# PSUM bank assignment for transposes and attention output, and per-step issue order, in both attention mixers

A Trainium2 kernel in raw Bass, reviewed for correctness before it was run.

## The reference

~~~python
import jax, jax.numpy as jnp
from jax import lax
import numpy as np
D_MODEL = 1024
BATCH = 1
SEQ = 1024
DEPTH = 2
CHUNK = 64
HEAD_DIM = 64
N_MIXERS = 2
SWA_Q_HEADS = 16
SWA_KV_HEADS = 4
SWA_WINDOW = 128
SWA_WIN_CHUNKS = SWA_WINDOW // CHUNK
FOX_HEADS = 16
FOX_QBLOCK = 128
D_FF = -(-8 * D_MODEL // (3 * 256)) * 256
ROPE_THETA = 10000.0
RMS_EPS = 1e-6
NEG_INF = -1e30
N_A_LAYERS = (DEPTH + 1) // 2
N_B_LAYERS = DEPTH // 2
kernel_name = "hybrid_swa_sink_fox_trunk"
def _rmsnorm(x, g):
    xf = x.astype(jnp.float32)
    y = xf * lax.rsqrt(jnp.mean(xf * xf, axis=-1, keepdims=True) + RMS_EPS)
    return (y * g.astype(jnp.float32)).astype(x.dtype)
def _rope_tables(seq_len):
    half = HEAD_DIM // 2
    inv_freq = ROPE_THETA ** (-jnp.arange(half, dtype=jnp.float32) / half)
    ang = jnp.arange(seq_len, dtype=jnp.float32)[:, None] * inv_freq[None, :]
    return jnp.cos(ang), jnp.sin(ang)
def _rope(t, cos, sin):
    half = HEAD_DIM // 2
    tf = t.astype(jnp.float32)
    t1, t2 = tf[..., :half], tf[..., half:]
    c = cos[None, :, None, :]
    s = sin[None, :, None, :]
    return jnp.concatenate([t1 * c - t2 * s, t2 * c + t1 * s], axis=-1).astype(t.dtype)
def _chunk_band(t, n_back):
    pad = ((0, 0),) * (t.ndim - 2)
    parts = []
    for p in range(n_back, 0, -1):
        parts.append(jnp.pad(t, ((0, 0), (p, 0)) + pad)[:, :-p])
    parts.append(t)
    return jnp.concatenate(parts, axis=2)
def _swa_sink_mixer(h, w_in, sinks, w_out, cos, sin):
    B, S, _ = h.shape
    nc = S // CHUNK
    G = SWA_Q_HEADS // SWA_KV_HEADS
    n_back = SWA_WIN_CHUNKS - 1
    qkv = h @ w_in
    q, k, v = jnp.split(qkv, [SWA_Q_HEADS * HEAD_DIM, (SWA_Q_HEADS + SWA_KV_HEADS) * HEAD_DIM], axis=-1)
    q = _rope(q.reshape(B, S, SWA_Q_HEADS, HEAD_DIM), cos, sin)
    k = _rope(k.reshape(B, S, SWA_KV_HEADS, HEAD_DIM), cos, sin)
    v = v.reshape(B, S, SWA_KV_HEADS, HEAD_DIM)
    q = q.reshape(B, nc, CHUNK, SWA_KV_HEADS, G, HEAD_DIM)
    kb = _chunk_band(k.reshape(B, nc, CHUNK, SWA_KV_HEADS, HEAD_DIM), n_back)
    vb = _chunk_band(v.reshape(B, nc, CHUNK, SWA_KV_HEADS, HEAD_DIM), n_back)
    logits = jnp.einsum('bcqhgd,bckhd->bchgqk', q, kb,
                        preferred_element_type=jnp.float32) * (HEAD_DIM ** -0.5)
    back = n_back - jnp.arange(SWA_WIN_CHUNKS * CHUNK) // CHUNK
    valid = jnp.arange(nc)[:, None] >= back[None, :]
    logits = jnp.where(valid[None, :, None, None, None, :], logits, NEG_INF)
    sink = jnp.broadcast_to(sinks.astype(jnp.float32).reshape(1, 1, SWA_KV_HEADS, G, 1, 1),
                            logits.shape[:-1] + (1,))
    probs = jax.nn.softmax(jnp.concatenate([logits, sink], axis=-1), axis=-1)[..., :-1]
    o = jnp.einsum('bchgqk,bckhd->bcqhgd', probs.astype(vb.dtype), vb)
    return o.reshape(B, S, SWA_Q_HEADS * HEAD_DIM) @ w_out
def _fox_mixer(h, w_in, f_bias, w_out):
    B, S, _ = h.shape
    HD = FOX_HEADS * HEAD_DIM
    nq = S // FOX_QBLOCK
    proj = h @ w_in
    q, k, v, f_logit = jnp.split(proj, [HD, 2 * HD, 3 * HD], axis=-1)
    q = q.reshape(B, S, FOX_HEADS, HEAD_DIM)
    k = k.reshape(B, S, FOX_HEADS, HEAD_DIM)
    v = v.reshape(B, S, FOX_HEADS, HEAD_DIM)
    log_f = jax.nn.log_sigmoid(f_logit.astype(jnp.float32) + f_bias.astype(jnp.float32))
    cum = jnp.cumsum(log_f, axis=1)
    cum_k = cum.transpose(0, 2, 1)
    q_blocks = q.reshape(B, nq, FOX_QBLOCK, FOX_HEADS, HEAD_DIM).transpose(1, 0, 2, 3, 4)
    c_blocks = cum.reshape(B, nq, FOX_QBLOCK, FOX_HEADS).transpose(1, 0, 3, 2)
    k_pos = jnp.arange(S)
    scale = HEAD_DIM ** -0.5
    def block(args):
        qb, cb, i = args
        s = jnp.einsum('bqhd,bkhd->bhqk', qb, k, preferred_element_type=jnp.float32) * scale
        s = s + cb[..., None] - cum_k[:, :, None, :]
        q_pos = i * FOX_QBLOCK + jnp.arange(FOX_QBLOCK)
        s = jnp.where((k_pos[None, :] <= q_pos[:, None])[None, None], s, NEG_INF)
        p = jax.nn.softmax(s, axis=-1)
        return jnp.einsum('bhqk,bkhd->bqhd', p.astype(v.dtype), v)
    o = lax.map(block, (q_blocks, c_blocks, jnp.arange(nq)))
    o = o.transpose(1, 0, 2, 3, 4).reshape(B, S, HD)
    return o @ w_out
def _swiglu(h, w_gate_up, w_down):
    gu = h @ w_gate_up
    g, u = jnp.split(gu, 2, axis=-1)
    return (jax.nn.silu(g) * u) @ w_down
def setup_inputs(seed: int = 0) -> dict:
    key = jax.random.key(seed)
    ks = jax.random.split(key, 16)
    f32 = jnp.float32
    D = D_MODEL
    swa_in_w = (SWA_Q_HEADS + 2 * SWA_KV_HEADS) * HEAD_DIM
    fox_in_w = 3 * FOX_HEADS * HEAD_DIM + FOX_HEADS
    x = jax.random.normal(ks[0], (BATCH, SEQ, D), f32)
    norm_mix = 1.0 + 0.05 * jax.random.normal(ks[1], (DEPTH, D), f32)
    norm_ffn = 1.0 + 0.05 * jax.random.normal(ks[2], (DEPTH, D), f32)
    swa_w_in = jax.random.normal(ks[3], (N_A_LAYERS, D, swa_in_w), f32) * D ** -0.5
    swa_sinks = jax.random.normal(ks[4], (N_A_LAYERS, SWA_Q_HEADS), f32)
    swa_w_out = jax.random.normal(ks[5], (N_A_LAYERS, SWA_Q_HEADS * HEAD_DIM, D), f32) * (SWA_Q_HEADS * HEAD_DIM) ** -0.5
    fox_w_in = jax.random.normal(ks[6], (N_B_LAYERS, D, fox_in_w), f32) * D ** -0.5
    fox_f_bias = (jnp.linspace(1.0, 6.0, FOX_HEADS, dtype=f32)[None, :]
                  + 0.1 * jax.random.normal(ks[7], (N_B_LAYERS, FOX_HEADS), f32))
    fox_w_out = jax.random.normal(ks[8], (N_B_LAYERS, FOX_HEADS * HEAD_DIM, D), f32) * (FOX_HEADS * HEAD_DIM) ** -0.5
    ffn_w_gate_up = jax.random.normal(ks[9], (DEPTH, D, 2 * D_FF), f32) * D ** -0.5
    ffn_w_down = jax.random.normal(ks[10], (DEPTH, D_FF, D), f32) * D_FF ** -0.5
    norm_final = 1.0 + 0.05 * jax.random.normal(ks[11], (D,), f32)
    return {"x": x, "norm_mix": norm_mix, "norm_ffn": norm_ffn,
            "swa_w_in": swa_w_in, "swa_sinks": swa_sinks, "swa_w_out": swa_w_out,
            "fox_w_in": fox_w_in, "fox_f_bias": fox_f_bias, "fox_w_out": fox_w_out,
            "ffn_w_gate_up": ffn_w_gate_up, "ffn_w_down": ffn_w_down,
            "norm_final": norm_final}
def reference(x, norm_mix, norm_ffn, swa_w_in, swa_sinks, swa_w_out,
              fox_w_in, fox_f_bias, fox_w_out, ffn_w_gate_up, ffn_w_down, norm_final):
    cos, sin = _rope_tables(x.shape[1])
    for i in range(DEPTH):
        h = _rmsnorm(x, norm_mix[i])
        j = i // N_MIXERS
        if i % N_MIXERS == 0:
            mix = _swa_sink_mixer(h, swa_w_in[j], swa_sinks[j], swa_w_out[j], cos, sin)
        else:
            mix = _fox_mixer(h, fox_w_in[j], fox_f_bias[j], fox_w_out[j])
        x = x + mix.astype(x.dtype)
        h = _rmsnorm(x, norm_ffn[i])
        x = x + _swiglu(h, ffn_w_gate_up[i], ffn_w_down[i]).astype(x.dtype)
    return _rmsnorm(x, norm_final)
_drawn_inputs = setup_inputs
def setup_inputs(seed=0):
    import zlib
    import numpy as np
    out = dict(_drawn_inputs(seed))
    spreads = {}
    factors = {'swa_sinks': 8.0}
    for name, (base, spread) in spreads.items():
        noise = np.random.default_rng([zlib.crc32(name.encode()), seed]).standard_normal(out[name].shape)
        drawn = base * np.exp(spread * noise) if base else spread * noise
        out[name] = __import__('jax').numpy.asarray(drawn.astype(out[name].dtype))
    for name, factor in factors.items():
        out[name] = (out[name] * factor).astype(out[name].dtype)
    return out
~~~

## The kernel before

This version passed the check below.

Parts that the change does not touch are left out, as marked.

~~~python
import numpy as np
from contextlib import ExitStack
import concourse.bass as bass
from concourse import mybir
FP32 = mybir.dt.float32
F32R = mybir.dt.float32r
BF16 = mybir.dt.bfloat16
ALU = mybir.AluOpType
ACT = mybir.ActivationFunctionType
AX = mybir.AxisListType
P = 128
SEQ = 1024
D = 1024
KD = D // P
TT = SEQ // P
HALF = SEQ // 2
HD = 64
CHUNK = 64
SWA_Q, SWA_KV = 16, 4
GQ = SWA_Q // SWA_KV
FOX_H = 16
D_FF = 2816
FT = D_FF // P
FF_GROUPS = (8, 7, 7)
SWA_IN = (SWA_Q + 2 * SWA_KV) * HD // P
FOX_IN = 3 * FOX_H * HD // P
EPS = 1e-6
SCALE = HD ** -0.5
BIG = 1e30
def trunk(nc, x, norm_mix, norm_ffn, swa_w_in, swa_sinks, swa_w_out, fox_w_in, fox_f_bias, fox_w_out,
          w_gate_up, w_down, norm_final, rope, masks, out):
    ctx = ExitStack()
    with ctx:
# ... lines 34 to 105 left out
        psum = nc.alloc_psum_tensor("psum", [P, 8 * HALF], FP32)
        bank = [psum[:, i * HALF:(i + 1) * HALF] for i in range(8)]
        x_scr = nc.dram_tensor("x_scr", [P, KD, SEQ], FP32).ap()
        swa_qkv = nc.dram_tensor("swa_qkv", [SWA_IN * P, SEQ], FP32).ap()
        fox_qkv = nc.dram_tensor("fox_qkv", [FOX_IN * P, SEQ], FP32).ap()
        cum_scr = nc.dram_tensor("cum_scr", [FOX_H, SEQ], FP32).ap()
        def sem(name):
            return ctx.enter_context(nc.semaphore(name))
# ... lines 114 to 159 left out
        C_F0 = C_O0 + KD
        C_A1 = C_F0 + 2 * FT + KD * len(FF_GROUPS)
        C_O1 = C_A1 + FOX_IN
        C_F1 = C_O1 + KD
        C_END = C_F1 + 2 * FT + KD * len(FF_GROUPS)
        def wait(eng, s, value):
            if not (isinstance(value, int) and value <= 0):
                eng.wait_ge(s, value)
        def ff_phases(c0):
            c, t, found = c0, 0, []
            for n in FF_GROUPS:
                found.append((c, c + 2 * n, t, n))
                c, t = c + 2 * n + KD, t + n
            return found
        def half(h):
            return slice(h * HALF, (h + 1) * HALF)
        def apart(eng):
            eng.nop(nofuse=True)
        block = ctx.enter_context(nc.Block())
        class Attention:
            def __init__(self, name):
# ... lines 181 to 187 left out
                self.max_done = sem(f"{name}_max_done")
                self.exp_done = sem(f"{name}_exp_done")
                self.sum_done = sem(f"{name}_sum_done")
                self.inv_done = sem(f"{name}_inv_done")
                self.norm_done = sem(f"{name}_norm_done")
                self.t_done = sem(f"{name}_t_done")
                self.ph_done = sem(f"{name}_ph_done")
                self.t_free = sem(f"{name}_t_free")
                self.pv_done = sem(f"{name}_pv_done")
                self.oh_done = sem(f"{name}_oh_done")
                self.o_free = sem(f"{name}_o_free")
                self.fills = [1 if i < 4 else 2 for i in range(TT)] if self.fox else [2] * TT
                self.v_at = 4
                self.unit_fills = sum(self.fills) + 2
                self.groups = TT // 2 if self.fox else TT
            def fill(self, u, t):
                last_unit = isinstance(u, int) and u == self.units - 1
                return 2 + self.unit_fills * u + sum(self.fills[:t]) + (2 if t > self.v_at and not last_unit else 0)
            def v_fill(self, u):
                if isinstance(u, int) and u == 0:
                    return 0
                return 2 + self.unit_fills * (u - 1) + sum(self.fills[:self.v_at + 1])
        swa, fox = Attention("swa"), Attention("fox")
        cum_in = [sem(f"fox_cum_in{e}") for e in range(2)]
        swa_row = sem("swa_row")
        N_CONST = 9
        GATE_STEPS = 14
        def a_step(pi, s, last):
            if s < 2 * TT:
                return 2 * pi + s // TT, s // TT, s % TT
            return None if last else (2 * pi + 2, 0, s - 2 * TT)
        def a_done(a, pi, s, first):
            if s == 0:
                return None if first else (2 * pi - 1, 1, TT - 1, pi - 1)
            e, t = (s - 1) // TT, (s - 1) % TT
            if a.fox and t % 2 == 0:
                return None
            return 2 * pi + e, e, t, pi
        def cols(t, a, n=P):
            return t[:, a:a + n]
        def rows(e):
            return slice(e * HD, (e + 1) * HD)
        def fox_w(t):
            return (t + 1) * P
        w_in_view = {"swa": swa_w_in[0].rearrange("(k p) n -> p k n", p=P),
                     "fox": fox_w_in[0].rearrange("(k p) n -> p k n", p=P)}
# ... lines 234 to 240 left out
        def _(sp):
            def load_w(c, p, src, n=KD):
                wait(sp, w_split, c - 1)
                sp.dma_start(w_raw[p][:, 0:n, :], src).then_inc(w_loaded[p], 16)
            def strip(view, m):
                return view[:, :, bass.ds(m * P, P)]
            def load_out_w(c0, view, i):
                for p in range(2):
                    load_w(c0 + 2 * i + p, p, strip(view, 2 * i + p))
            def load_unit(a, u, e):
                if a.fox:
                    wait(sp, a.q_lo, u)
                    for r in range(2):
                        sp.dma_start(q_raw[rows(r), :], a.qkv[bass.ds(u * HD, HD), :]).then_inc(a.q_in, 16)
                else:
                    for pr in range(2):
                        wait(sp, a.q_lo, 2 * u + pr)
                        sp.dma_start(q_raw[:, :], a.qkv[bass.ds((2 * u + pr) * P, P), :]).then_inc(a.q_in, 16)
                        if pr == 0:
                            load_kv(a, u, e)
                if a.fox:
                    load_kv(a, u, e)
                    wait(sp, a.max_done, TT * (u - 1))
                    sp.dma_start(cum_all[e][:, :], cum_scr[bass.ds(u, 1), :].to_broadcast([P, SEQ])).then_inc(cum_in[e], 16)
            def load_kv(a, u, e):
                heads_q = FOX_H if a.fox else SWA_Q
                wait(sp, a.k_lo, u)
                for r in range(2):
                    sp.dma_start(k_raw[rows(r), :], a.qkv[bass.ds((heads_q + u) * HD, HD), :]).then_inc(a.k_in, 16)
                if not (isinstance(u, int) and u == 0):
                    sp.wait_ge(a.t_done, a.v_fill(u - 1) + 2)
                for r in range(2):
                    sp.dma_start(v_raw[rows(r), :], a.qkv[bass.ds((heads_q + a.units + u) * HD, HD), :]).then_inc(a.v_in, 16)
# ... lines 274 to 282 left out
            def attention_loads(a):
# ... lines 284 to 294 left out
                else:
                    for u in range(1, a.units):
                        load_unit(a, u, u % 2)
                sp.wait_ge(a.pv_done, a.groups * a.units)
                k = 2 if a.fox else 0
                sp.dma_start(x_t[:, 0:2, :], x_scr[:, 0:2, :]).then_inc(x_back[k], 16)
# ... lines 301 to 346 left out
        def _(pool):
# ... lines 348 to 373 left out
            def sum_squares(c0, k):
                def pair(i, first):
                    for p in range(2):
                        for h in range(2):
                            n = 16 * k + 4 * i + 2 * p + h
                            pool.wait_ge(sq_done, n + 1)
                            wait(pool, sq_used, n)
                            if first and p == 0:
                                nc.gpsimd.tensor_copy(ssq[:, half(h)], sq[h][:, :]).then_inc(sq_used, 1)
# ... lines 383 to 402 left out
        def _(act):
            def high(c, p):
                act.wait_ge(w_loaded[p], 8 * (c - p) + 16)
                wait(act, mm_done, 2 * c - 2)
                nc.scalar.activation(w_hi[p][:, :, :], w_raw[p][:, :, :], ACT.Copy).then_inc(w_high, 1)
            def norm_root(k):
                act.wait_ge(nat_done, k + 1)
                nc.scalar.activation(nat_y[:, :], bank[5][:, 0:TT], ACT.Sqrt, bias=eps_c[:, :], scale=1.0 / D)\
                    .then_inc(sd_done, 1)
            def norm_spread(k):
                for h in range(2):
                    act.wait_ge(bc_done, 2 * k + h + 1)
                    nc.scalar.activation(rstd[:, half(h)], bank[6 + h], ACT.Copy).then_inc(rstd_ready, 1)
            def store_strip(c, m, s, value, dst):
                act.wait_ge(s, value)
                act.dma_start(dst[bass.ds(m * P, P), :], work_c[:, :]).then_inc(qkv_stored, 16)
            def exps(a, u, e, t):
# ... lines 420 to 422 left out
                if a.fox:
                    s = score[sl][:, 0:fox_w(t)]
                    nc.scalar.activation(s, s, ACT.Exp, bias=neg_max[sl][:, 0:1], scale=-1.0,
                                         accum_out=psum_l[sl][:, 0:1]).then_inc(a.exp_done, 1)
                    return
                for g in range(GQ):
                    w0 = 0 if t else P
                    s = score[sl][:, g * 2 * P + w0:(g + 1) * 2 * P]
                    nc.scalar.activation(s, s, ACT.Exp, bias=neg_max[sl][:, g:g + 1], scale=-1.0,
                                         accum_out=psum_l[sl][:, g:g + 1])
                nc.scalar.activation(sink_e[sl][:, :], sink_e[sl][:, :], ACT.Exp).then_inc(a.exp_done, 1)
            def probs_high(a, u, e, t):
                g, par = (t // 2, t // 2 % 2) if a.fox else (t, t % 2)
                wait(act, a.pv_done, a.groups * u + g - 1)
                for j in range(a.fills[t]):
                    f = a.fill(u, t) + j
                    tb = bank[4 + (a.fill(e, t) + j) % 2]
                    act.wait_ge(a.t_done, f + 1)
                    nb = min(4, t + 1 - 4 * j)
                    if a.fox:
                        nc.scalar.activation(fox_p_hi[par][:, 4 * j:4 * j + nb, t % 2 * P:t % 2 * P + P],
                                             tb[:, 0:nb * P].rearrange("p (b q) -> p b q", q=P), ACT.Copy)\
                            .then_inc(a.ph_done, 1)
                    else:
                        nc.scalar.activation(swa_p_hi[par][:, j, :], tb, ACT.Copy).then_inc(a.ph_done, 1)
            def values_high(a, u, e):
                wait(act, a.pv_done, a.groups * (u - 1))
                for j in range(2):
                    act.wait_ge(a.t_done, a.v_fill(u) + j + 1)
                    nc.scalar.activation(v_hi[e][:, 4 * j:4 * j + 4, :],
                                         bank[4 + (a.v_fill(e) + j) % 2].rearrange("p (b q) -> p b q", q=P),
                                         ACT.Copy).then_inc(a.ph_done, 1)
            def query_high(a, u, e, pr=0):
                if a.fox:
                    act.wait_ge(a.q_in, 32 * (u + 1))
                    dst = fox_q_hi[e][:, :]
                else:
                    act.wait_ge(a.q_in, 16 * (2 * u + pr + 1))
                    dst = swa_q_hi[e][:, pr, :]
                wait(act, a.qk_done, TT * (u - 1))
                nc.scalar.activation(dst, q_raw[:, :], ACT.Copy, scale=-1.0).then_inc(a.q_hi, 1)
            def key_high(a, u, e):
                act.wait_ge(a.k_in, 32 * (u + 1))
                wait(act, a.qk_done, TT * (u - 1))
                dst = fox_k[e] if a.fox else swa_k_hi[e]
                nc.scalar.activation(dst[:, :], k_raw[:, :], ACT.Copy).then_inc(a.k_hi, 1)
            def result_high(a, u, e, t, pi):
                g = t // 2 if a.fox else t
                pb = bank[6 + g % 2]
                act.wait_ge(a.pv_done, a.groups * u + g + 1)
                if a.fox:
                    apart(act)
                    nc.scalar.activation(o_hi[rows(e), bass.ds(pi, 1), 2 * P * g:2 * P * (g + 1)],
                                         pb[rows(e), 0:2 * P].unsqueeze(1), ACT.Copy).then_inc(a.oh_done, 1)
                else:
                    for r in range(2):
                        last = nc.scalar.activation(
                            o_hi[rows(r), 2 * u:2 * u + 2, t * P:(t + 1) * P],
                            pb.rearrange("p (a b q) -> p a b q", a=2, b=2)[rows(r), :, r, :], ACT.Copy)
                    last.then_inc(a.oh_done, 1)
            def pair_act(a, pi, first, last):
                for s in range(2 * TT):
                    u, e, t = a_step(pi, s, last)
                    if ahead := a_step(pi, s + 2, last):
                        exps(a, *ahead)
                    probs_high(a, u, e, t)
                    if nxt := a_step(pi, (s // TT + 1) * TT, last):
                        if t == 0:
                            query_high(a, nxt[0], nxt[1])
                        if t == 1:
                            key_high(a, nxt[0], nxt[1])
                        if t == 2 and not a.fox:
                            query_high(a, nxt[0], nxt[1], 1)
                        if t == a.v_at:
                            values_high(a, nxt[0], nxt[1])
                    if done := a_done(a, pi, s, first):
                        result_high(a, *done)
                if last:
                    result_high(a, 2 * pi + 1, 1, TT - 1, pi)
            def attention(a):
                query_high(a, 0, 0)
                key_high(a, 0, 0)
                if not a.fox:
                    query_high(a, 0, 0, 1)
                values_high(a, 0, 0)
# ... lines 508 to 514 left out
            def update(c0, k, store=False, final=False):
                def pair(i, ahead=True):
                    for p in range(2):
                        c = c0 + 2 * i + p
                        m = 2 * i + p
                        for h in range(2):
# ... lines 521 to 525 left out
                            nc.scalar.activation(dst, xs, ACT.Copy, scale=gains[:, k + 1, bass.ds(m, 1)])\
                                .then_inc(hi_done, 1)
                            wait(act, sq_used, n - 1)
                            apart(act)
                            nc.scalar.activation(sq[h][:, :].unsqueeze(1), xs, ACT.Square).then_inc(sq_done, 1)
# ... lines 531 to 577 left out
            for t in range(TT):
# ... lines 579 to 581 left out
                act.wait_ge(start_copy, 2 * t + 1)
                wait(act, start_sum, t)
                nc.scalar.activation(start_sq[:, :, :], x_t[:, :, t * P:(t + 1) * P], ACT.Square)\
                    .then_inc(start_copy, 1)
# ... lines 586 to 638 left out
        def _(dve):
            V = nc.vector
# ... lines 641 to 649 left out
            def norm_factor(k):
                dve.wait_ge(sd_done, k + 1)
                step(V.tensor_scalar(nat_v[:, :], bank[5][:, 0:TT], 1.0 / D, EPS, ALU.mult, ALU.add))
                step(V.reciprocal(nat_y[:, :], nat_y[:, :]))
                step(V.tensor_tensor(nat_t[:, :], nat_y[:, :], nat_y[:, :], ALU.mult))
# ... lines 655 to 664 left out
            def scores(a, u, e, t):
# ... lines 666 to 669 left out
                if a.fox:
# ... lines 671 to 674 left out
                    V.tensor_tensor_reduce(out=score[sl][:, 0:w], in0=ps[:, 0:w], in1=cum_all[e][:, 0:w],
                                           scale=SCALE, scalar=3.0e38, op0=ALU.add, op1=ALU.min,
                                           accum_out=neg_max[sl][:, 0:1]).then_inc(a.max_done, 1)
                    return
                if t == 0:
                    V.memset(score[sl][:, :].rearrange("p (g w) -> p g w", g=GQ)[:, :, 0:P], 0.0)
                w0 = 0 if t else P
                for g in range(GQ):
                    at0 = g % 2 * HALF + g // 2 * 2 * P
                    V.tensor_tensor_reduce(out=score[sl][:, g * 2 * P + w0:(g + 1) * 2 * P],
                                           in0=ps[:, at0 + w0:at0 + 2 * P],
                                           in1=band[:, :, :].rearrange("p a b -> p (a b)")[:, w0:2 * P],
                                           scale=SCALE, scalar=sinks[:, GQ * u + g:GQ * u + g + 1],
# ... lines 688 to 692 left out
            def inverse(a, u, e, t):
                n = TT * u + t
                sl = (TT * e + t) % 4
                dve.wait_ge(a.exp_done, n + 1)
                if a.fox:
                    V.reciprocal(inv_l[sl][:, 0:1], psum_l[sl][:, 0:1]).then_inc(a.inv_done, 1)
                else:
                    V.tensor_tensor(psum_l[sl][:, :], psum_l[sl][:, :], sink_e[sl][:, :], ALU.add)\
                        .then_inc(a.sum_done, 1)
                    dve.wait_ge(a.sum_done, n + 1)
                    V.reciprocal(inv_l[sl][:, :], psum_l[sl][:, :]).then_inc(a.inv_done, 1)
            def probs_low(a, u, e, t):
                par = t // 2 % 2 if a.fox else t % 2
                for j in range(a.fills[t]):
                    f = a.fill(u, t) + j
                    tb = bank[4 + (a.fill(e, t) + j) % 2]
                    dve.wait_ge(a.ph_done, f + 1)
                    nb = min(4, t + 1 - 4 * j)
                    if a.fox:
                        at0 = (slice(None), slice(4 * j, 4 * j + nb), slice(t % 2 * P, t % 2 * P + P))
                        V.tensor_tensor(fox_p_lo[par][at0], tb[:, 0:nb * P].rearrange("p (b q) -> p b q", q=P),
                                        fox_p_hi[par][at0].bitcast(FP32), ALU.subtract).then_inc(a.t_free, 1)
                    else:
                        V.tensor_tensor(swa_p_lo[par][:, j, :], tb, swa_p_hi[par][:, j, :].bitcast(FP32),
                                        ALU.subtract).then_inc(a.t_free, 1)
            def values_low(a, u, e):
                for j in range(2):
                    dve.wait_ge(a.ph_done, a.v_fill(u) + j + 1)
                    at0 = (slice(None), slice(4 * j, 4 * j + 4), slice(None))
                    V.tensor_tensor(v_lo[e][at0], bank[4 + (a.v_fill(e) + j) % 2].rearrange("p (b q) -> p b q", q=P),
                                    v_hi[e][at0].bitcast(FP32), ALU.subtract).then_inc(a.t_free, 1)
            def query_low(a, u, e, pr=0):
                if a.fox:
                    dve.wait_ge(a.q_hi, u + 1)
                    hi, lo = fox_q_hi[e][:, :], fox_q_lo[e][:, :]
                else:
                    dve.wait_ge(a.q_hi, 2 * u + pr + 1)
                    hi, lo = swa_q_hi[e][:, pr, :], swa_q_lo[e][:, pr, :]
                V.scalar_tensor_tensor(out=lo, in0=q_raw[:, :], scalar=-1.0, in1=hi.bitcast(FP32),
                                       op0=ALU.mult, op1=ALU.subtract).then_inc(a.q_lo, 1)
            def key_low(a, u, e):
                dve.wait_ge(a.k_hi, u + 1)
                if a.fox:
                    k = fox_k[e][rows(1), :]
                    V.tensor_tensor(k, k_raw[rows(1), :], k.bitcast(FP32), ALU.subtract).then_inc(a.k_lo, 1)
                else:
                    V.tensor_tensor(swa_k_lo[e][:, :], k_raw[:, :], swa_k_hi[e][:, :].bitcast(FP32), ALU.subtract)\
                        .then_inc(a.k_lo, 1)
            def result_low(a, u, e, t, pi):
                g = t // 2 if a.fox else t
                pb = bank[6 + g % 2]
                dve.wait_ge(a.oh_done, a.groups * u + g + 1)
                if a.fox:
                    at0 = (rows(e), bass.ds(pi, 1), slice(2 * P * g, 2 * P * (g + 1)))
                    V.tensor_tensor(o_lo[at0], pb[rows(e), 0:2 * P].unsqueeze(1), o_hi[at0].bitcast(FP32),
                                    ALU.subtract).then_inc(a.o_free, 1)
                else:
                    for r in range(2):
                        at0 = (rows(r), slice(2 * u, 2 * u + 2), slice(t * P, (t + 1) * P))
                        last = V.tensor_tensor(o_lo[at0],
                                               pb.rearrange("p (a b q) -> p a b q", a=2, b=2)[rows(r), :, r, :],
                                               o_hi[at0].bitcast(FP32), ALU.subtract)
                    last.then_inc(a.o_free, 1)
            def pair_dve(a, pi, first, last):
                for s in range(2 * TT):
                    u, e, t = a_step(pi, s, last)
                    if ahead := a_step(pi, s + 3, last):
                        scores(a, *ahead)
                    if ahead := a_step(pi, s + 2, last):
                        inverse(a, *ahead)
                    probs_low(a, u, e, t)
                    if nxt := a_step(pi, (s // TT + 1) * TT, last):
                        if t == 0:
                            query_low(a, nxt[0], nxt[1])
                        if t == 1:
                            key_low(a, nxt[0], nxt[1])
                        if t == 2 and not a.fox:
                            query_low(a, nxt[0], nxt[1], 1)
                        if t == a.v_at:
                            values_low(a, nxt[0], nxt[1])
                    if done := a_done(a, pi, s, first):
                        result_low(a, *done)
                if last:
                    result_low(a, 2 * pi + 1, 1, TT - 1, pi)
            def attention(a):
                query_low(a, 0, 0)
                key_low(a, 0, 0)
                if not a.fox:
                    query_low(a, 0, 0, 1)
                values_low(a, 0, 0)
# ... lines 783 to 791 left out
                pair_dve(a, a.units // 2 - 1, False, True)
            def update(c0, k, back=None, ahead_last=True, final=False, plain=False):
                def pair(i, ahead=True, back_sem=None):
                    if back_sem is not None:
                        dve.wait_ge(back_sem, 16)
                    for p in range(2):
                        c = c0 + 2 * i + p
                        m = 2 * i + p
                        for h in range(2):
                            dve.wait_ge(mm_done, 2 * c + h + 1)
                            xs = x_t[:, bass.ds(m, 1), half(h)]
                            V.tensor_tensor(xs, bank[2 * p + h].unsqueeze(1), xs, ALU.add).then_inc(evac_done, 1)
                        if not (plain or final):
                            for h in range(2):
                                n = 16 * k + 4 * i + 2 * p + h
# ... lines 807 to 812 left out
                        if ahead:
                            low(c + 2, p)
                pair(0, back_sem=x_back[back] if back is not None else None)
                if back is not None:
                    dve.wait_ge(x_back[back + 1], 16)
                if final:
# ... lines 819 to 824 left out
            def ffn(layer, c0, k):
                for gi, (cg, cd, t0, n) in enumerate(ff_phases(c0)):
                    def pair(j):
                        tile = FT * layer + t0 + j
                        c = cg + 2 * j
                        if not (isinstance(tile, int) and tile == 0):
                            dve.wait_ge(prod_done, 2 * tile)
                        for h in range(2):
                            scale_half(c, h, work_a, bank[h])
                        low(c + 2, 0)
                        if not (isinstance(tile, int) and tile == 0):
                            dve.wait_ge(hid_ready, 2 * tile)
                        for h in range(2):
# ... lines 838 to 863 left out
            V.tensor_copy(causal_bf[:, :], causal[:, :]).then_inc(const_ready, 1)
            V.tensor_scalar(sinks[:, :], sinks[:, :], -1.0, None, ALU.mult).then_inc(const_ready, 1)
            for t in range(TT):
                wc = work_c[:, :].rearrange("p (k q) -> p k q", q=P)
                dve.wait_ge(start_copy, 2 * t + 1)
                wait(dve, h_ready, t)
                V.tensor_tensor(wc, x_t[:, :, t * P:(t + 1) * P], gains[:, 0, :].unsqueeze(2).to_broadcast([P, KD, P]), ALU.mult)\
                    .then_inc(start_gain, 1)
# ... lines 872 to 922 left out
            G = [g[:, :] for g in gate]
# ... lines 924 to 962 left out
        def _(pe):
            T = nc.tensor
            def chunk(c, p, n, mh, ml, ready=None, after=None):
                pe.wait_ge(w_split, c + 1)
                for h in range(2):
                    wait(pe, evac_done, 2 * c + h - 3)
                    for k in range(n):
                        if ready:
                            ready(h, k)
                        T.matmul(bank[2 * p + h], w_hi[p][:, k, :], mh[:, k, half(h)], start=k == 0, stop=False)
                        T.matmul(bank[2 * p + h], w_hi[p][:, k, :], ml[:, k, half(h)], start=False, stop=False)
                        last = T.matmul(bank[2 * p + h], w_lo[p][:, k, :], mh[:, k, half(h)], start=False,
                                        stop=k == n - 1)
                    last.then_inc(mm_done, 1)
                    if after:
                        after(h)
            def norm_sums(k):
# ... lines 980 to 984 left out
                for t in range(TT):
                    last = T.matmul(bank[5][:, t:t + 1], ssq[:, t * P:(t + 1) * P], ones[:, 0:1], start=True, stop=True)
                last.then_inc(nat_done, 1)
            def norm_bc(k):
                pe.wait_ge(diag_done, k_diag(k) + 1)
                for h in range(2):
                    T.matmul(bank[6 + h], ones[:, :], diag[:, 4 * h:4 * h + 4, :], start=True, stop=True)\
                        .then_inc(bc_done, 1)
            def k_diag(k):
                return k
            def linear(c0, pairs, n, mh, ml, ready=None, norm=None):
                def after0(h):
                    if norm is not None and h == 0:
                        norm_sums(norm)
                def after1(h):
                    if norm is not None and h == 0:
                        norm_bc(norm)
                chunk(c0, 0, n, mh, ml, ready, after0)
                chunk(c0 + 1, 1, n, mh, ml, None, after1)
            def linear_rest(c0, pairs, n, mh, ml, first=1):
                with pe.Fori(first, pairs) as i:
                    for p in range(2):
                        chunk(c0 + 2 * i + p, p, n, mh, ml)
            def h_wait(base):
                def ready(h, k):
                    pe.wait_ge(h_ready, base + 2 * k + h + 1)
                return ready
            def qk(a, u, e, t):
                n = TT * u + t
                slot = t % 2
                wait(pe, a.max_done, n - 1)
                if t == 0:
                    pe.wait_ge(a.q_lo, u + 1 if a.fox else 2 * u + 2)
                    pe.wait_ge(a.k_lo, u + 1)
                qs = slice(t * P, (t + 1) * P)
                if a.fox:
                    w = fox_w(t)
                    for cc in range(0, w, HALF):
                        ww = min(HALF, w - cc)
                        ps = bank[2 * slot + cc // HALF][:, 0:ww]
                        diagonal = cc + ww == w
                        T.matmul(ps, fox_q_hi[e][:, qs], fox_k[e][:, cc:cc + ww], start=True, stop=False)
                        last = T.matmul(ps, fox_q_lo[e][:, qs], fox_k[e][:, cc:cc + ww], start=False,
                                        stop=not diagonal)
                        if diagonal:
                            last = T.matmul(ps[:, ww - P:ww], ident_bf[:, :], causal_bf[:, :], start=False, stop=True)
                else:
                    k0 = (t - 1) * P if t else 0
                    w0 = 0 if t else P
                    for pr in range(2):
                        for n3, (qq, kk) in enumerate(((swa_q_hi, swa_k_hi), (swa_q_hi, swa_k_lo),
                                                       (swa_q_lo, swa_k_hi))):
                            for r in range(2):
                                last = T.matmul(bank[2 * slot + r][:, pr * 2 * P + w0:(pr + 1) * 2 * P],
                                                qq[e][rows(r), pr, qs], kk[e][rows(r), k0:(t + 1) * P],
                                                start=n3 == 0, stop=n3 == 2)
                last.then_inc(a.qk_done, 1)
            def transposes(a, u, e, t):
                n = TT * u + t
                sl = (TT * e + t) % 4
                pe.wait_ge(a.norm_done, n + 1)
                for j in range(a.fills[t]):
                    f = a.fill(u, t) + j
                    tb = bank[4 + (a.fill(e, t) + j) % 2]
                    wait(pe, a.t_free, f - 1)
                    nb = min(4, t + 1 - 4 * j) if a.fox else GQ
                    for b in range(nb):
                        at0 = (4 * j + b) * P if a.fox else b * 2 * P + j * P
                        last = T.transpose(tb[:, b * P:(b + 1) * P], score[sl][:, at0:at0 + P], ident[:, :])
                    last.then_inc(a.t_done, 1)
            def v_transposes(a, u, e):
                pe.wait_ge(a.v_in, 32 * (u + 1))
                for j in range(2):
                    f = a.v_fill(u) + j
                    tb = bank[4 + (a.v_fill(e) + j) % 2]
                    wait(pe, a.t_free, f - 1)
                    for b in range(4):
                        last = T.transpose(tb[:, b * P:(b + 1) * P], cols(v_raw, (4 * j + b) * P), ident[:, :])
                    last.then_inc(a.t_done, 1)
            def pv(a, u, e, t, pi):
                g, par = (t // 2, t // 2 % 2) if a.fox else (t, t % 2)
                pb = bank[6 + g % 2]
                pe.wait_ge(a.t_free, a.fill(u, t) + a.fills[t])
                wait(pe, a.o_free, a.groups * u + g - 1)
                if a.fox:
                    terms = [(k, k, slice(0 if k < t else P, 2 * P)) for k in range(t + 1)]
                    ph, pl = fox_p_hi[par], fox_p_lo[par]
                else:
                    terms = [(t - 1 + j, j, slice(0, HALF)) for j in range(0 if t else 1, 2)]
                    ph, pl = swa_p_hi[par], swa_p_lo[par]
                for i, (vt, pt, cs) in enumerate(terms):
                    T.matmul(pb[:, cs], v_hi[e][:, vt, :], ph[:, pt, cs], start=i == 0, stop=False)
                    T.matmul(pb[:, cs], v_hi[e][:, vt, :], pl[:, pt, cs], start=False, stop=False)
                    last = T.matmul(pb[:, cs], v_lo[e][:, vt, :], ph[:, pt, cs], start=False, stop=i == len(terms) - 1)
                last.then_inc(a.pv_done, 1)
            def pair_pe(a, pi, first, last):
                for s in range(2 * TT):
                    u, e, t = a_step(pi, s, last)
                    if ahead := a_step(pi, s + 3, last):
                        qk(a, *ahead)
                    transposes(a, u, e, t)
                    if t == a.v_at:
                        if nxt := a_step(pi, (s // TT + 1) * TT, last):
                            v_transposes(a, nxt[0], nxt[1])
                    if done := a_done(a, pi, s, first):
                        pv(a, *done)
                if last:
                    pv(a, 2 * pi + 1, 1, TT - 1, pi)
            def attention(a):
                pe.wait_ge(evac_done, 2 * (C_O1 if a.fox else C_O0))
                pe.wait_ge(rstd_ready, 6 if a.fox else 2)
                v_transposes(a, 0, 0)
                qk(a, 0, 0, 0)
                qk(a, 0, 0, 1)
                qk(a, 0, 0, 2)
                pair_pe(a, 0, True, False)
# ... lines 1101 to 1104 left out
            def out_projection(a, c0):
                pe.wait_ge(a.o_free, a.groups * a.units)
                linear(c0, KD // 2, KD, o_hi, o_lo)
                linear_rest(c0, KD // 2, KD, o_hi, o_lo)
# ... lines 1109 to 1120 left out
            for t in range(TT):
# ... lines 1122 to 1124 left out
                for k in range(KD):
                    at0 = t % 2 * D + k * P
                    last = T.transpose(psum[:, at0:at0 + P], start_x[t % 2][:, k * P:(k + 1) * P], ident[:, :])
                last.then_inc(xin_t, 1)
            pe.wait_ge(start_copy, 2 * TT - 1)
# ... lines 1130 to 1139 left out
            for h in range(2):
                for k in range(KD):
                    dst = bank[4 + h][0:FOX_H, :]
                    T.matmul(dst, wf_hi[:, k, :], h_hi[:, k, half(h)], start=k == 0, stop=False)
                    T.matmul(dst, wf_hi[:, k, :], h_lo[:, k, half(h)], start=False, stop=False)
# ... lines 1145 to 1153 left out
            for t in range(TT):
                if t >= 2:
                    pe.wait_ge(out_ready, t - 1)
                for k in range(KD):
                    at0 = t % 2 * D + k * P
                    last = T.transpose(psum[:, at0:at0 + P], x_fin[:, k, t * P:(t + 1) * P], ident[:, :])
                last.then_inc(out_t, 1)
_INS = ["x", "norm_mix", "norm_ffn", "swa_w_in", "swa_sinks", "swa_w_out", "fox_w_in", "fox_f_bias", "fox_w_out",
# ... lines 1162 to 1174 left out
def kernel(**inputs):
# ... lines 1176 to 1180 left out
    for name in _INS:
        a = np.ascontiguousarray(inputs[name])
        arrays[f"in_{name}"] = a
        args[name] = nc.dram_tensor(f"in_{name}", a.shape, mybir.dt.from_np(a.dtype), kind="ExternalInput").ap()
    for name, a in (("rope", rope), ("masks", masks)):
        arrays[f"in_{name}"] = a
        args[name] = nc.dram_tensor(f"in_{name}", a.shape, FP32, kind="ExternalInput").ap()
    out = nc.dram_tensor("out_0", (1, SEQ, D), FP32, kind="ExternalOutput").ap()
# ... lines 1189 to 1194 left out
~~~

## The change

The change gives the probability and value transposes three PSUM banks (4, 5 and 7) in rotation instead of two, so the tensor engine can run further ahead of evacuation. The attention output keeps a single bank, 6. A table `turns`, two units long, fixes the bank of every fill, and `bank_of` also returns how many fills ago that bank was last used, from which the reuse wait is formed. Within each step, the transposes and their two evacuations now come before the look-ahead work of later steps.

~~~diff
--- before.py
+++ after.py
@@ -199,15 +199,27 @@
                 self.fills = [1 if i < 4 else 2 for i in range(TT)] if self.fox else [2] * TT
                 self.v_at = 4
                 self.unit_fills = sum(self.fills) + 2
                 self.groups = TT // 2 if self.fox else TT
+                n = 2 * self.unit_fills
+                self.turns = [T_BANKS[i % 3] for i in range(n)]
+                if n % 3 == 1:
+                    self.turns[-1] = T_BANKS[1]
             def fill(self, u, t):
                 last_unit = isinstance(u, int) and u == self.units - 1
                 return 2 + self.unit_fills * u + sum(self.fills[:t]) + (2 if t > self.v_at and not last_unit else 0)
             def v_fill(self, u):
                 if isinstance(u, int) and u == 0:
                     return 0
                 return 2 + self.unit_fills * (u - 1) + sum(self.fills[:self.v_at + 1])
+            def bank_of(self, u, e, t, j):
+                known = u if isinstance(u, int) else 2 + e if t is not None or e else 4
+                f = (self.v_fill(known) if t is None else self.fill(known, t)) + j - 2
+                n = len(self.turns)
+                ago = next(d for d in range(1, n) if self.turns[(f - d) % n] == self.turns[f % n])
+                return bank[self.turns[f % n]], ago
+        T_BANKS = (4, 5, 7)
+        O_BANK = 6
         swa, fox = Attention("swa"), Attention("fox")
         cum_in = [sem(f"fox_cum_in{e}") for e in range(2)]
         swa_row = sem("swa_row")
         N_CONST = 9
@@ -435,9 +447,9 @@
                 g, par = (t // 2, t // 2 % 2) if a.fox else (t, t % 2)
                 wait(act, a.pv_done, a.groups * u + g - 1)
                 for j in range(a.fills[t]):
                     f = a.fill(u, t) + j
-                    tb = bank[4 + (a.fill(e, t) + j) % 2]
+                    tb = a.bank_of(u, e, t, j)[0]
                     act.wait_ge(a.t_done, f + 1)
                     nb = min(4, t + 1 - 4 * j)
                     if a.fox:
                         nc.scalar.activation(fox_p_hi[par][:, 4 * j:4 * j + nb, t % 2 * P:t % 2 * P + P],
@@ -449,9 +461,9 @@
                 wait(act, a.pv_done, a.groups * (u - 1))
                 for j in range(2):
                     act.wait_ge(a.t_done, a.v_fill(u) + j + 1)
                     nc.scalar.activation(v_hi[e][:, 4 * j:4 * j + 4, :],
-                                         bank[4 + (a.v_fill(e) + j) % 2].rearrange("p (b q) -> p b q", q=P),
+                                         a.bank_of(u, e, None, j)[0].rearrange("p (b q) -> p b q", q=P),
                                          ACT.Copy).then_inc(a.ph_done, 1)
             def query_high(a, u, e, pr=0):
                 if a.fox:
                     act.wait_ge(a.q_in, 32 * (u + 1))
@@ -467,9 +479,9 @@
                 dst = fox_k[e] if a.fox else swa_k_hi[e]
                 nc.scalar.activation(dst[:, :], k_raw[:, :], ACT.Copy).then_inc(a.k_hi, 1)
             def result_high(a, u, e, t, pi):
                 g = t // 2 if a.fox else t
-                pb = bank[6 + g % 2]
+                pb = bank[O_BANK]
                 act.wait_ge(a.pv_done, a.groups * u + g + 1)
                 if a.fox:
                     apart(act)
                     nc.scalar.activation(o_hi[rows(e), bass.ds(pi, 1), 2 * P * g:2 * P * (g + 1)],
@@ -482,11 +494,11 @@
                     last.then_inc(a.oh_done, 1)
             def pair_act(a, pi, first, last):
                 for s in range(2 * TT):
                     u, e, t = a_step(pi, s, last)
+                    probs_high(a, u, e, t)
                     if ahead := a_step(pi, s + 2, last):
                         exps(a, *ahead)
-                    probs_high(a, u, e, t)
                     if nxt := a_step(pi, (s // TT + 1) * TT, last):
                         if t == 0:
                             query_high(a, nxt[0], nxt[1])
                         if t == 1:
@@ -704,9 +716,9 @@
             def probs_low(a, u, e, t):
                 par = t // 2 % 2 if a.fox else t % 2
                 for j in range(a.fills[t]):
                     f = a.fill(u, t) + j
-                    tb = bank[4 + (a.fill(e, t) + j) % 2]
+                    tb = a.bank_of(u, e, t, j)[0]
                     dve.wait_ge(a.ph_done, f + 1)
                     nb = min(4, t + 1 - 4 * j)
                     if a.fox:
                         at0 = (slice(None), slice(4 * j, 4 * j + nb), slice(t % 2 * P, t % 2 * P + P))
@@ -718,9 +730,9 @@
             def values_low(a, u, e):
                 for j in range(2):
                     dve.wait_ge(a.ph_done, a.v_fill(u) + j + 1)
                     at0 = (slice(None), slice(4 * j, 4 * j + 4), slice(None))
-                    V.tensor_tensor(v_lo[e][at0], bank[4 + (a.v_fill(e) + j) % 2].rearrange("p (b q) -> p b q", q=P),
+                    V.tensor_tensor(v_lo[e][at0], a.bank_of(u, e, None, j)[0].rearrange("p (b q) -> p b q", q=P),
                                     v_hi[e][at0].bitcast(FP32), ALU.subtract).then_inc(a.t_free, 1)
             def query_low(a, u, e, pr=0):
                 if a.fox:
                     dve.wait_ge(a.q_hi, u + 1)
@@ -739,9 +751,9 @@
                     V.tensor_tensor(swa_k_lo[e][:, :], k_raw[:, :], swa_k_hi[e][:, :].bitcast(FP32), ALU.subtract)\
                         .then_inc(a.k_lo, 1)
             def result_low(a, u, e, t, pi):
                 g = t // 2 if a.fox else t
-                pb = bank[6 + g % 2]
+                pb = bank[O_BANK]
                 dve.wait_ge(a.oh_done, a.groups * u + g + 1)
                 if a.fox:
                     at0 = (rows(e), bass.ds(pi, 1), slice(2 * P * g, 2 * P * (g + 1)))
                     V.tensor_tensor(o_lo[at0], pb[rows(e), 0:2 * P].unsqueeze(1), o_hi[at0].bitcast(FP32),
@@ -755,13 +767,13 @@
                     last.then_inc(a.o_free, 1)
             def pair_dve(a, pi, first, last):
                 for s in range(2 * TT):
                     u, e, t = a_step(pi, s, last)
+                    probs_low(a, u, e, t)
                     if ahead := a_step(pi, s + 3, last):
                         scores(a, *ahead)
                     if ahead := a_step(pi, s + 2, last):
                         inverse(a, *ahead)
-                    probs_low(a, u, e, t)
                     if nxt := a_step(pi, (s // TT + 1) * TT, last):
                         if t == 0:
                             query_low(a, nxt[0], nxt[1])
                         if t == 1:
@@ -1044,10 +1056,10 @@
                 sl = (TT * e + t) % 4
                 pe.wait_ge(a.norm_done, n + 1)
                 for j in range(a.fills[t]):
                     f = a.fill(u, t) + j
-                    tb = bank[4 + (a.fill(e, t) + j) % 2]
-                    wait(pe, a.t_free, f - 1)
+                    tb, ago = a.bank_of(u, e, t, j)
+                    wait(pe, a.t_free, f - ago + 1)
                     nb = min(4, t + 1 - 4 * j) if a.fox else GQ
                     for b in range(nb):
                         at0 = (4 * j + b) * P if a.fox else b * 2 * P + j * P
                         last = T.transpose(tb[:, b * P:(b + 1) * P], score[sl][:, at0:at0 + P], ident[:, :])
@@ -1055,18 +1067,18 @@
             def v_transposes(a, u, e):
                 pe.wait_ge(a.v_in, 32 * (u + 1))
                 for j in range(2):
                     f = a.v_fill(u) + j
-                    tb = bank[4 + (a.v_fill(e) + j) % 2]
-                    wait(pe, a.t_free, f - 1)
+                    tb, ago = a.bank_of(u, e, None, j)
+                    wait(pe, a.t_free, f - ago + 1)
                     for b in range(4):
                         last = T.transpose(tb[:, b * P:(b + 1) * P], cols(v_raw, (4 * j + b) * P), ident[:, :])
                     last.then_inc(a.t_done, 1)
             def pv(a, u, e, t, pi):
                 g, par = (t // 2, t // 2 % 2) if a.fox else (t, t % 2)
-                pb = bank[6 + g % 2]
+                pb = bank[O_BANK]
                 pe.wait_ge(a.t_free, a.fill(u, t) + a.fills[t])
-                wait(pe, a.o_free, a.groups * u + g - 1)
+                wait(pe, a.o_free, a.groups * u + g)
                 if a.fox:
                     terms = [(k, k, slice(0 if k < t else P, 2 * P)) for k in range(t + 1)]
                     ph, pl = fox_p_hi[par], fox_p_lo[par]
                 else:
@@ -1079,11 +1091,11 @@
                 last.then_inc(a.pv_done, 1)
             def pair_pe(a, pi, first, last):
                 for s in range(2 * TT):
                     u, e, t = a_step(pi, s, last)
+                    transposes(a, u, e, t)
                     if ahead := a_step(pi, s + 3, last):
                         qk(a, *ahead)
-                    transposes(a, u, e, t)
                     if t == a.v_at:
                         if nxt := a_step(pi, (s // TT + 1) * TT, last):
                             v_transposes(a, nxt[0], nxt[1])
                     if done := a_done(a, pi, s, first):
~~~

## The check

The check is the build for the chip, then a run in the instruction-level simulator with its race detector on. The run must end, and the outputs must be finite and agree with the reference within bounds. The ways it can end:

A. it passes
B. a data race: two accesses to the same memory (SBUF, PSUM or DRAM) that nothing orders, a PSUM bank conflict among them
C. a semaphore race: a wait that different increments can meet, or an increment or clear that is not ordered with a wait and can change what the wait sees
D. deadlock or hang: instructions wait on each other for ever, whether the build finds the cycle, the simulator stops, or the run times out
E. NaN or inf turns up in an output or on the way
F. wrong values: finite, but they differ from the reference by more than the check allows
G. a read of memory that was never written or still holds another tile's data, or an access out of bounds
H. the build refuses the kernel: no space, an operand or instruction that the hardware rules do not allow, or a check of the builder such as low-precision accumulation
I. the chip stops the program with an error

## The review, before the run

**Fill numbering (least trusted place).** `turns` has 2 × `unit_fills` entries: 36 for SWA and 28 for FoX. 36 divides by 3, so every `ago` is 3. 28 leaves 1, so entry 27 becomes bank 5 and the wrap reads 24:4, 25:5, 26:7, 27:5, 0:4, 1:5, 2:7. The values of `ago` there are 2 for entries 27 and 1, and 4 for entries 0 and 2. No two neighbouring fills share a bank.

The first fills, f = 0 and 1, map to entries −2 and −1. In FoX these are banks 7 and 5. f = 3 (bank 5) waits `t_free` ≥ 3−2+1 = 2, and f = 4 (bank 7) waits ≥ 1. Both name the right earlier fill.

**Symbolic units.** Inside the FoX loop `u` is not an int, so `known` is `2 + e`, or 4 for the values of an even unit.
- The table spans two units, so only parity matters. 2 and 3 match 2·pi and 2·pi+1.
- `v_fill(3)` and `v_fill(4)` use units 2 and 3, which have the right parities.
- None of these is unit 15, so the last-unit branch in `fill` cannot misfire.
- The peeled first and last pairs use integer units and continue the same sequence. The last unit drops its value fills in `f` and in `bank_of` alike.

**Banks 4, 5, 7.** PE writes, ACT reads after `t_done` ≥ f+1, DVE reads after `ph_done` ≥ f+1 and increments `t_free`. PE rewrites after `wait(pe, a.t_free, f - ago + 1)`. DVE frees fills in order: steps 0–4, the two value fills, then steps 5–7. PE, ACT and DVE all obtain the bank from `bank_of`.

**Bank 6.** One bank now needs every earlier result gone. `wait(pe, a.o_free, a.groups * u + g)` says exactly that, and `o_free` follows `oh_done`, so both readers are covered.

**Bank 7 at entry and exit.** In the code shown it is otherwise used by `norm_bc`. `pe.wait_ge(rstd_ready, 6 if a.fox else 2)` orders the ACT reads before the first transpose. On the way out, `out_projection` waits for all of `o_free`, which DVE raises after every `probs_low`.

**Deadlock.** At step s, PE runs transposes(s), qk(s+3), pv(s−1). ACT runs probs_high(s), exps(s+2), result_high(s−1). DVE runs probs_low(s), scores(s+3), inverse(s+2), result_low(s−1).
- transposes(s) needs inverse(s) from DVE step s−2. Since `ago` ≥ 2, it needs at most the first DVE work of step s−1.
- scores(s+3) needs qk(s+3) of the same PE step, behind transposes(s) only.
- pv(s−1) in SWA needs result_low(s−2), at the end of DVE step s−1. That needs pv(s−2) from PE step s−1.
- The second value fill at t = 4 needs probs_low(4), which DVE now issues first.
- qk(s+3) needs scores(s+1), from DVE step s−2.

Every edge points to an earlier step or an earlier place in the same one, so there is no cycle.

**Orderings carried by program order.** A score slot is rewritten four steps later, after `qk_done`. That now follows transposes(s) as well as transposes(s−1), which is stronger than before. `inv_l`, `psum_l` and `neg_max` keep their chains through `qk_done`, `max_done` and `exp_done`. Q, K, V and probability buffers keep explicit waits on `qk_done` and `pv_done`.

**End of attention.** `a_step` returns None past the last pair, so no look-ahead trails the final `probs_low`. The reload of `x_t` after `pv_done` is as safe as before.

**Scope, semaphores, numerics.** `T_BANKS` is assigned before `Attention("swa")` runs. Each changed wait watches a semaphore raised by one engine only. Arithmetic, shapes and accumulation flags are unchanged, and within attention no accumulation group shares a bank with transposes.

The remaining doubt is unseen code that might touch bank 7 around the FoX gate.

Chances: A 90%, B 4%, C 1%, D 2%, E 0.5%, F 1%, G 0.5%, H 0.5%, I 0.5%.

Forecast: A

## The result

The version passed the check.

## An earlier try

An earlier version of this change failed with a data race:

~~~text
PsumBankConflict: PSUM bank conflict (core 0): Activation READ(psum) and the earlier PE WRITE(psum) both use PSUM bank 5, partitions 0-31, and nothing orders them: the earlier instruction is PE instruction #6767 and engine Activation is only synchronized with PE instructions through #6751. Two engines may not access one 2048-byte PSUM bank within the same 32-partition quadrant at the same time, reads included and whether or not their bytes overlap (here partitions 0-127 on PE and 0-127 on Activation): the bank is one single-ported RAM per partition and the hardware does not arbitrate. On trn2 the NEFF runs to completion and NRT reports TRAINIUM_NC_ERROR_TYPE_PSUM_COLLISION (NRT_EXEC_COMPLETED_WITH_ERR, code 1004), a colliding read can return corrupted data and a colliding Activation or DVE write is mostly dropped; measured for every pairing of a PE write, an Activation read or write and a DVE read or write in one block, clean across quadrants and across banks. Order the two with a semaphore wait, or put them on different banks. (neuron-cc's scheduler fences such pairs, in a pass concourse does not run; Tile serializes the accesses to each PSUM bank.)
[cut]
~~~

From that version to this one:

~~~diff
--- before.py
+++ after.py
@@ -206,19 +206,19 @@
                     self.turns[-1] = T_BANKS[1]
             def fill(self, u, t):
                 last_unit = isinstance(u, int) and u == self.units - 1
                 return 2 + self.unit_fills * u + sum(self.fills[:t]) + (2 if t > self.v_at and not last_unit else 0)
             def v_fill(self, u):
                 if isinstance(u, int) and u == 0:
                     return 0
                 return 2 + self.unit_fills * (u - 1) + sum(self.fills[:self.v_at + 1])
             def bank_of(self, u, e, t, j):
-                known = u if isinstance(u, int) else e
+                known = u if isinstance(u, int) else 2 + e if t is not None or e else 4
                 f = (self.v_fill(known) if t is None else self.fill(known, t)) + j - 2
                 n = len(self.turns)
                 ago = next(d for d in range(1, n) if self.turns[(f - d) % n] == self.turns[f % n])
                 return bank[self.turns[f % n]], ago
         T_BANKS = (4, 5, 7)
         O_BANK = 6
         swa, fox = Attention("swa"), Attention("fox")
         cum_in = [sem(f"fox_cum_in{e}") for e in range(2)]
         swa_row = sem("swa_row")
~~~

## Which parts matter

Each of these was run through the same check:

- the change without its part at lines 763 to 1049 (from `probs_low(a, u, e, t)`) of the kernel before: failed with a data race ("PsumBankConflict: PSUM bank conflict (core 0): DVE READ(psum) and the earlier PE WRITE(psum) both use PSUM bank 4, partitions 0-31, and nothing orders them: the earlier instruction is PE instruction #718 and engine DVE is only synchronized with PE instructions through #714. Two engines may not access one 2048-byte PSUM bank within the same 32-partition quadrant at the same time, reads included and whether or not their bytes overlap (here partitions 0-127 on PE and 0-127 on DVE): the bank is one single-ported RAM per partition and the hardware does not ar")
- the change without its part at lines 1059 to 1085 (from `tb = bank[4 + (a.v_fill(e) + j) % 2]`) of the kernel before: failed with a data race ("PsumBankConflict: PSUM bank conflict (core 0): Activation READ(psum) and the earlier PE WRITE(psum) both use PSUM bank 5, partitions 0-31, and nothing orders them: the earlier instruction is PE instruction #658 and engine Activation is only synchronized with PE instructions through #654. Two engines may not access one 2048-byte PSUM bank within the same 32-partition quadrant at the same time, reads included and whether or not their bytes overlap (here partitions 0-127 on PE and 0-127 on Activation): the bank is one single-ported RAM per partition and the")

## Why

**The bank must be the same on three engines.** PE fills a bank, ACT reads it, DVE reads it, and each engine works out the bank on its own. PE, ACT and DVE all call `a.bank_of`, and PE's wait `wait(pe, a.t_free, f - ago + 1)` comes from the same table. The wait relies on the table entry belonging to the real fill `f`.

**The slip that broke it.** In the earlier try a symbolic unit used `known = u if isinstance(u, int) else e`.
- For the value fills of an even unit, `known` was 0, and `v_fill(0)` takes its early `return 0`. The entries became −2 and −1, which are 26 and 27 of FoX's 28: banks 7 and 5.
- The real place of an even unit's values is `v_fill(4)` − 2 = 48, which is entry 20 modulo 28. Entries 20 and 21 are banks 7 and 4.
- So the second value fill landed in bank 5. The next fill, the first of t = 5, is entry 22, also bank 5. Its `ago` is 3, so PE waited only for the fill three back and wrote bank 5 over the value fill that ACT still had to read.

The message names bank 5, an ACT read and a PE write, with PE known only through #6751 of #6767. If only matmuls and transposes are numbered, the gap of 16 is the 12 matmuls of `pv` at t = 3 plus the 4 transposes of the first fill of t = 5.

The cure, `2 + e if t is not None or e else 4`, keeps `v_fill` off its special case. The other symbolic calls were already right: `v_fill(1)` and `v_fill(3)` both give entry 6. The old two-bank formula tolerated 0, because the real start of an even unit's values, such as `v_fill(2)` = 22, is even too.

**Engines that disagree.** Without lines 1059 to 1085, `v_transposes` goes back to banks 4 and 5, while ACT reads the first SWA values from entries 34 and 35, banks 5 and 7. ACT waits for the first fill only and reads bank 5 while PE writes the second fill there. The gap from #654 to #658 is those four transposes.

**A leftover call.** Without lines 763 to 1049, DVE issues `probs_low` twice per step and `transposes` keeps the old banks and wait. Counting on from #658: three `qk` calls of 12 end at #694, `transposes` of step 0 at #702, and `qk` of step 3 at #714. The first fill of step 1 ends at #718.
- The old formula puts that fill in bank 4. Its wait, `t_free` ≥ 3, is already met by the values and the first copy of `probs_low`.
- The second copy, standing after `scores` of step 3, re-reads bank 4 for step 0. The race at #718 needs both halves of the removed part. By the code the leftover call alone would still race one fill later: the second fill of step 1 is entry 3, bank 4, and its new wait is also `t_free` ≥ 3. Neither half alone was run.

**One output bank.** `wait(pe, a.o_free, a.groups * u + g)` lets PE write bank 6 only after DVE's last read of the previous result, which follows ACT's by `oh_done`. Keeping `g - 1` would let PE write it too early. That single slip was not run; the second run reverted it together with other lines.

**Table wrap.** `self.turns[-1] = T_BANKS[1]` keeps entries 27 and 0 apart. Without it both would be bank 4, entry 0 with `ago` 1, which by the code is still ordered but leaves no fill of slack. Not run.

**Unsettled.** No run isolates the new order inside the steps on ACT, DVE or PE, and none shows whether the change is faster.

## On a chip

The PSUM page says the chip does not arbitrate a bank shared by two engines in one 32-partition quadrant, and reports error 1004. The simulator enforced that rule in the failing runs shown, and reported no such conflict in the passing version. Run time on the chip, and whether the third transpose bank pays for the single output bank, are not run; nothing shown settles them.

## The review in hindsight

The forecast was right. The deciding step was the check of symbolic units: "`v_fill(3)` and `v_fill(4)` use units 2 and 3, which have the right parities." That is the exact place where the earlier try broke.

The review stopped short there. It ruled out the last-unit branch of `fill`, but did not name the other special case, the `return 0` in `v_fill`. That branch is why the number cannot be 0; 4 avoids it, and 2 would give the same entry.

One claim in the deadlock part is wrong: "Since `ago` ≥ 2, it needs at most the first DVE work of step s−1." The second fill of t = 5 has `ago` 3, and the fill three back is the first value fill. `values_low` frees that one late in DVE step 4, behind `scores` of step 7 and `inverse` of step 6. The conclusion still holds, because `qk` of step 7 stands before `v_transposes` in PE's step 4 and, in the code shown, every `pv` that path waits for belongs to PE step 3 or earlier. The edge should have been walked rather than covered by a general bound.

## What to carry to other kernels

When a buffer's slot is computed from a representative index inside a runtime loop, compare it with the real index for every residue that the slot pattern distinguishes (here, both parities of the unit). Look first at special cases in the counting function, such as an early return for index 0. A representative that was right modulo two banks can be wrong modulo a longer table. Check too that every engine takes the slot from the same function, that the reuse wait matches that slot's true distance, and that a moved call has left no copy behind.
